# GLA stage start: the first two transposed-key copies move to the vector engine, and the tensor engine enters the stage before the pool engine has finished the gate products

A Trainium2 kernel in raw Bass, reviewed for correctness before it was run.

## The reference

~~~python
import math
import jax, jax.numpy as jnp
from jax import lax
import numpy as np
D_MODEL = 1024
BATCH = 1
SEQ = 128
DEPTH = 2
DEC_BATCH = 1
DEC_SEQ = 512
PAST_LEN = 128
GRID_W = 64
HEAD_DIM = 64
GQA_HEADS = 8
GQA_KV_HEADS = 2
GQA_GROUP = GQA_HEADS // GQA_KV_HEADS
GLA_HEADS = 4
GLA_DK = 64
GLA_DV = 128
GLA_RANK = 16
GLA_TAU = 16.0
GLA_CHUNK = 64
DIFF_HEADS = 4
DIFF_DV = 2 * HEAD_DIM
N_BRANCH = 3
BRANCH_W = 512
FFN_HIDDEN = ((8 * D_MODEL + 3 * 256 - 1) // (3 * 256)) * 256
ROPE_THETA = 10000.0
Q_BLOCK = 128
EPS = 1e-6
SPLIT_SIZES = (
    GQA_HEADS * HEAD_DIM, GQA_KV_HEADS * HEAD_DIM, GQA_KV_HEADS * HEAD_DIM,
    GLA_HEADS * GLA_DK, GLA_HEADS * GLA_DK, GLA_HEADS * GLA_DV, 2 * GLA_RANK, GLA_HEADS * GLA_DV,
    DIFF_HEADS * 2 * HEAD_DIM, DIFF_HEADS * 2 * HEAD_DIM, DIFF_HEADS * DIFF_DV,
    N_BRANCH * D_MODEL,
)
N_IN = sum(SPLIT_SIZES)
kernel_name = 'hybrid_diffusion_gqa_gla_diffattn_step'
def rms_norm(x, g):
    x32 = x.astype(jnp.float32)
    y = x32 * lax.rsqrt(jnp.mean(x32 * x32, axis=-1, keepdims=True) + EPS)
    return (y * g.astype(jnp.float32)).astype(x.dtype)
def split_columns(z):
    points, acc = [], 0
    for s in SPLIT_SIZES[:-1]:
        acc += s
        points.append(acc)
    return jnp.split(z, points, axis=-1)
def axial_rope_angles(n_tokens):
    n_rows = n_tokens // GRID_W
    row = jnp.repeat(jnp.arange(n_rows, dtype=jnp.float32), GRID_W)
    col = jnp.tile(jnp.arange(GRID_W, dtype=jnp.float32), n_rows)
    n_freq = HEAD_DIM // 4
    freqs = ROPE_THETA ** (-jnp.arange(n_freq, dtype=jnp.float32) / n_freq)
    return row[:, None] * freqs, col[:, None] * freqs
def rope_half(x, ang):
    ang = ang.reshape((1, ang.shape[0]) + (1,) * (x.ndim - 3) + (ang.shape[-1],))
    cos, sin = jnp.cos(ang), jnp.sin(ang)
    x1, x2 = jnp.split(x, 2, axis=-1)
    return jnp.concatenate([x1 * cos - x2 * sin, x2 * cos + x1 * sin], axis=-1)
def apply_axial_rope(x, angles):
    ang_row, ang_col = angles
    x32 = x.astype(jnp.float32)
    half = HEAD_DIM // 2
    out = jnp.concatenate([rope_half(x32[..., :half], ang_row), rope_half(x32[..., half:], ang_col)], axis=-1)
    return out.astype(x.dtype)
def sweep_query_blocks(fn, q):
    b, n = q.shape[:2]
    nb = n // Q_BLOCK
    blocks = jnp.moveaxis(q.reshape((b, nb, Q_BLOCK) + q.shape[2:]), 1, 0)
    out = lax.map(fn, blocks)
    return jnp.moveaxis(out, 0, 1).reshape((b, n) + out.shape[3:])
def gqa_block(q, k, v):
    s = jnp.einsum('bqkgd,bskd->bkgqs', q, k).astype(jnp.float32) * (HEAD_DIM ** -0.5)
    p = jax.nn.softmax(s, axis=-1).astype(v.dtype)
    return jnp.einsum('bkgqs,bskd->bqkgd', p, v)
def diff_block(q, k, v, lam):
    s = jnp.einsum('bqhmd,bshmd->bhmqs', q, k).astype(jnp.float32) * (HEAD_DIM ** -0.5)
    p = jax.nn.softmax(s, axis=-1)
    p = p[:, :, 0] - lam * p[:, :, 1]
    return jnp.einsum('bhqs,bshe->bqhe', p.astype(v.dtype), v)
def gla_chunked(q, k, v, log_a, s0):
    b, n, h, dk = q.shape
    dv = v.shape[-1]
    nc = n // GLA_CHUNK
    f32 = jnp.float32
    q = q.astype(f32).reshape(b, nc, GLA_CHUNK, h, dk)
    k = k.astype(f32).reshape(b, nc, GLA_CHUNK, h, dk)
    v = v.astype(f32).reshape(b, nc, GLA_CHUNK, h, dv)
    cum = jnp.cumsum(log_a.astype(f32).reshape(b, nc, GLA_CHUNK, h, dk), axis=2)
    last = cum[:, :, -1]
    q_dec = q * jnp.exp(cum)
    k_inv = k * jnp.exp(-cum)
    k_to_end = k * jnp.exp(last[:, :, None] - cum)
    mask = jnp.tril(jnp.ones((GLA_CHUNK, GLA_CHUNK), dtype=bool))
    a = jnp.where(mask, jnp.einsum('bcihd,bcjhd->bchij', q_dec, k_inv), 0.0)
    o_intra = jnp.einsum('bchij,bcjhe->bcihe', a, v)
    ds = jnp.einsum('bcjhd,bcjhe->bchde', k_to_end, v)
    def step(s, inp):
        decay, d = inp
        return decay[..., None] * s + d, s
    s_final, s_prev = lax.scan(step, s0.astype(f32), (jnp.moveaxis(jnp.exp(last), 1, 0), jnp.moveaxis(ds, 1, 0)))
    s_prev = jnp.moveaxis(s_prev, 0, 1)
    o_inter = jnp.einsum('bcihd,bchde->bcihe', q_dec, s_prev)
    return (o_intra + o_inter).reshape(b, n, h, dv), s_final
def gla_bidirectional(q, k, v, log_a, s0):
    o_f, s_f = gla_chunked(q, k, v, log_a[:, :, 0], s0[:, 0])
    flip = lambda t: jnp.flip(t, axis=1)
    o_b, s_b = gla_chunked(flip(q), flip(k), flip(v), flip(log_a[:, :, 1]), s0[:, 1])
    return o_f + flip(o_b), jnp.stack([s_f, s_b], axis=1)
def token_mixers(h, p, l, angles, ctx):
    b, n = h.shape[:2]
    (gq, gk, gv, lq, lk, lv, lr, lgo, dq, dk, dv, merge) = split_columns(h @ p['w_in'][l])
    gq = rms_norm(gq.reshape(b, n, GQA_HEADS, HEAD_DIM), p['gqa_q_norm'][l])
    gk = rms_norm(gk.reshape(b, n, GQA_KV_HEADS, HEAD_DIM), p['gqa_k_norm'][l])
    gv = gv.reshape(b, n, GQA_KV_HEADS, HEAD_DIM)
    dq = rms_norm(dq.reshape(b, n, DIFF_HEADS, 2, HEAD_DIM), p['diff_q_norm'][l])
    dk = rms_norm(dk.reshape(b, n, DIFF_HEADS, 2, HEAD_DIM), p['diff_k_norm'][l])
    dv = dv.reshape(b, n, DIFF_HEADS, DIFF_DV)
    if angles is not None:
        gq, gk = apply_axial_rope(gq, angles), apply_axial_rope(gk, angles)
        dq, dk = apply_axial_rope(dq, angles), apply_axial_rope(dk, angles)
    if ctx is None:
        gk_all, gv_all, dk_all, dv_all = gk, gv, dk, dv
        s0 = jnp.zeros((b, 2, GLA_HEADS, GLA_DK, GLA_DV), jnp.float32)
    else:
        c_gk, c_gv, c_state, c_dk, c_dv = ctx
        gk_all = jnp.concatenate([gk, c_gk.astype(gk.dtype)], axis=1)
        gv_all = jnp.concatenate([gv, c_gv.astype(gv.dtype)], axis=1)
        dk_all = jnp.concatenate([dk, c_dk.astype(dk.dtype)], axis=1)
        dv_all = jnp.concatenate([dv, c_dv.astype(dv.dtype)], axis=1)
        s0 = c_state
    gqa_out = sweep_query_blocks(lambda qb: gqa_block(qb, gk_all, gv_all),
                                 gq.reshape(b, n, GQA_KV_HEADS, GQA_GROUP, HEAD_DIM)).reshape(b, n, BRANCH_W)
    lq = lq.reshape(b, n, GLA_HEADS, GLA_DK) * (GLA_DK ** -0.5)
    lk = lk.reshape(b, n, GLA_HEADS, GLA_DK)
    lv = lv.reshape(b, n, GLA_HEADS, GLA_DV)
    z = jnp.einsum('bnzr,zrf->bnzf', lr.reshape(b, n, 2, GLA_RANK), p['gla_alpha_up'][l]) + p['gla_alpha_bias'][l]
    log_a = (jax.nn.log_sigmoid(z.astype(jnp.float32)) / GLA_TAU).reshape(b, n, 2, GLA_HEADS, GLA_DK)
    o_gla, s_new = gla_bidirectional(lq, lk, lv, log_a, s0)
    gla_out = rms_norm(o_gla.astype(h.dtype), p['gla_out_norm'][l]) * jax.nn.silu(lgo.reshape(b, n, GLA_HEADS, GLA_DV))
    gla_out = gla_out.reshape(b, n, BRANCH_W)
    lam_init = 0.8 - 0.6 * math.exp(-0.3 * l)
    lp = p['diff_lambda'][l].astype(jnp.float32)
    lam = jnp.exp(jnp.sum(lp[0] * lp[1])) - jnp.exp(jnp.sum(lp[2] * lp[3])) + lam_init
    d_out = sweep_query_blocks(lambda qb: diff_block(qb, dk_all, dv_all, lam), dq)
    diff_out = (rms_norm(d_out, p['diff_sub_norm'][l]) * (1.0 - lam_init)).reshape(b, n, BRANCH_W)
    outs = jnp.stack([gqa_out, gla_out, diff_out], axis=2)
    y = jnp.einsum('bnie,ied->bnid', outs, p['w_branch'][l])
    gates = jax.nn.sigmoid(merge.reshape(b, n, N_BRANCH, D_MODEL))
    mixed = jnp.sum(gates * y, axis=2) @ p['w_out'][l]
    return mixed, (gk, gv, s_new.astype(h.dtype), dk, dv)
def layer(x, cond, p, l, angles, ctx):
    mod = jax.nn.silu(cond) @ p['w_mod'][l] + p['b_mod'][l]
    sh1, sc1, g1, sh2, sc2, g2 = jnp.split(mod, 6, axis=-1)
    h = rms_norm(x, p['norm1'][l]) * (1.0 + sc1) + sh1
    mixed, ctx_out = token_mixers(h, p, l, angles, ctx)
    x = x + g1 * mixed
    h = rms_norm(x, p['norm2'][l]) * (1.0 + sc2) + sh2
    a, u = jnp.split(h @ p['w_ffn_in'][l], 2, axis=-1)
    x = x + g2 * ((jax.nn.silu(a) * u) @ p['w_ffn_out'][l])
    return x, ctx_out
def setup_inputs(seed: int = 0) -> dict:
    key = jax.random.key(seed)
    ks = jax.random.split(key, 32)
    nrm = lambda k, shape, s=1.0: jax.random.normal(k, shape, jnp.float32) * s
    gain = lambda k, shape: 1.0 + 0.02 * jax.random.normal(k, shape, jnp.float32)
    return {
        'x_prompt': nrm(ks[0], (BATCH, SEQ, D_MODEL)),
        'x_sample': nrm(ks[1], (DEC_BATCH, DEC_SEQ, D_MODEL)),
        'c': nrm(ks[2], (DEC_BATCH, D_MODEL)),
        'cache_gqa_k': nrm(ks[3], (DEC_BATCH, DEPTH, PAST_LEN, GQA_KV_HEADS, HEAD_DIM)),
        'cache_gqa_v': nrm(ks[4], (DEC_BATCH, DEPTH, PAST_LEN, GQA_KV_HEADS, HEAD_DIM)),
        'state_gla': nrm(ks[5], (DEC_BATCH, DEPTH, 2, GLA_HEADS, GLA_DK, GLA_DV)),
        'cache_diff_k': nrm(ks[6], (DEC_BATCH, DEPTH, PAST_LEN, DIFF_HEADS, 2, HEAD_DIM)),
        'cache_diff_v': nrm(ks[7], (DEC_BATCH, DEPTH, PAST_LEN, DIFF_HEADS, DIFF_DV)),
        'c_ctx': nrm(ks[8], (D_MODEL,)),
        'w_mod': nrm(ks[9], (DEPTH, D_MODEL, 6 * D_MODEL), 0.5 * D_MODEL ** -0.5),
        'b_mod': nrm(ks[10], (DEPTH, 6 * D_MODEL), 0.01),
        'norm1': gain(ks[11], (DEPTH, D_MODEL)),
        'norm2': gain(ks[12], (DEPTH, D_MODEL)),
        'w_in': nrm(ks[13], (DEPTH, D_MODEL, N_IN), D_MODEL ** -0.5),
        'gqa_q_norm': gain(ks[14], (DEPTH, HEAD_DIM)),
        'gqa_k_norm': gain(ks[15], (DEPTH, HEAD_DIM)),
        'gla_alpha_up': nrm(ks[16], (DEPTH, 2, GLA_RANK, GLA_HEADS * GLA_DK), GLA_RANK ** -0.5),
        'gla_alpha_bias': nrm(ks[17], (DEPTH, 2, GLA_HEADS * GLA_DK), 0.1),
        'gla_out_norm': gain(ks[18], (DEPTH, GLA_DV)),
        'diff_q_norm': gain(ks[19], (DEPTH, HEAD_DIM)),
        'diff_k_norm': gain(ks[20], (DEPTH, HEAD_DIM)),
        'diff_lambda': nrm(ks[21], (DEPTH, 4, HEAD_DIM), 0.1),
        'diff_sub_norm': gain(ks[22], (DEPTH, DIFF_DV)),
        'w_branch': nrm(ks[23], (DEPTH, N_BRANCH, BRANCH_W, D_MODEL), BRANCH_W ** -0.5),
        'w_out': nrm(ks[24], (DEPTH, D_MODEL, D_MODEL), D_MODEL ** -0.5),
        'w_ffn_in': nrm(ks[25], (DEPTH, D_MODEL, 2 * FFN_HIDDEN), D_MODEL ** -0.5),
        'w_ffn_out': nrm(ks[26], (DEPTH, FFN_HIDDEN, D_MODEL), FFN_HIDDEN ** -0.5),
    }
def reference(x_prompt, x_sample, c, cache_gqa_k, cache_gqa_v, state_gla, cache_diff_k, cache_diff_v,
              c_ctx, w_mod, b_mod, norm1, norm2, w_in, gqa_q_norm, gqa_k_norm, gla_alpha_up, gla_alpha_bias,
              gla_out_norm, diff_q_norm, diff_k_norm, diff_lambda, diff_sub_norm, w_branch, w_out,
              w_ffn_in, w_ffn_out):
    p = {
        'w_mod': w_mod, 'b_mod': b_mod, 'norm1': norm1, 'norm2': norm2, 'w_in': w_in,
        'gqa_q_norm': gqa_q_norm, 'gqa_k_norm': gqa_k_norm, 'gla_alpha_up': gla_alpha_up,
        'gla_alpha_bias': gla_alpha_bias, 'gla_out_norm': gla_out_norm, 'diff_q_norm': diff_q_norm,
        'diff_k_norm': diff_k_norm, 'diff_lambda': diff_lambda, 'diff_sub_norm': diff_sub_norm,
        'w_branch': w_branch, 'w_out': w_out, 'w_ffn_in': w_ffn_in, 'w_ffn_out': w_ffn_out,
    }
    y_prompt = x_prompt
    cond_ctx = c_ctx[None, None, :]
    ctx_tensors = []
    for l in range(DEPTH):
        y_prompt, ctx_t = layer(y_prompt, cond_ctx, p, l, None, None)
        ctx_tensors.append(ctx_t)
    new_gqa_k = jnp.stack([t[0] for t in ctx_tensors], axis=1)
    new_gqa_v = jnp.stack([t[1] for t in ctx_tensors], axis=1)
    new_state_gla = jnp.stack([t[2] for t in ctx_tensors], axis=1)
    new_diff_k = jnp.stack([t[3] for t in ctx_tensors], axis=1)
    new_diff_v = jnp.stack([t[4] for t in ctx_tensors], axis=1)
    angles = axial_rope_angles(x_sample.shape[1])
    y_sample = x_sample
    cond_lat = c[:, None, :]
    for l in range(DEPTH):
        ctx = (cache_gqa_k[:, l], cache_gqa_v[:, l], state_gla[:, l], cache_diff_k[:, l], cache_diff_v[:, l])
        y_sample, _ = layer(y_sample, cond_lat, p, l, angles, ctx)
    return (y_prompt, y_sample, new_gqa_k, new_gqa_v, new_state_gla, new_diff_k, new_diff_v)
_drawn_inputs = setup_inputs
def setup_inputs(seed=0):
    import zlib
    import numpy as np
    out = dict(_drawn_inputs(seed))
    spreads = {}
    factors = {'cache_gqa_k': 8.0,
     'cache_gqa_v': 7.8,
     'state_gla': 8.0,
     'norm2': 6.828,
     'gqa_q_norm': 8.0,
     'gqa_k_norm': 7.666,
     'gla_out_norm': 22.955,
     'diff_q_norm': 8.0,
     'diff_k_norm': 2.916,
     'diff_lambda': 3.588,
     'diff_sub_norm': 30.863,
     'cache_diff_k': 8.0,
     'cache_diff_v': 8.0}
    for name, (base, spread) in spreads.items():
        noise = np.random.default_rng([zlib.crc32(name.encode()), seed]).standard_normal(out[name].shape)
        drawn = base * np.exp(spread * noise) if base else spread * noise
        out[name] = __import__('jax').numpy.asarray(drawn.astype(out[name].dtype))
    for name, factor in factors.items():
        out[name] = (out[name] * factor).astype(out[name].dtype)
    return out
~~~

## The kernel before

This version passed the check below.

Parts that the change does not touch are left out, as marked.

~~~python
import math
from contextlib import ExitStack, contextmanager
import numpy as np
import concourse.bass as bass
from concourse import mybir
F32 = mybir.dt.float32
F32R = mybir.dt.float32r
I32 = mybir.dt.int32
ACT = mybir.ActivationFunctionType
ALU = mybir.AluOpType
AX = mybir.AxisListType
ds = bass.ds
P = 128
D = 1024
KT = D // P
DEPTH = 2
SEQ, DEC, PAST = 128, 512, 128
TT = (SEQ + DEC) // P
CTX = TT - 1
HALF = 320
TILE_AT = [0, 128, 384, 512, 256]
POS = [0, 1, 3, 4, 2]
T = 2 * HALF
HD = 64
BW = 512
RANK = 16
TAU = 16.0
CH = 64
NCH = T // CH
FF = 2816
FT = FF // P
EPS = 1e-6
SLAB = 2048
BLK = 512
W256 = 256
MG = 32
C_GQ, C_GK, C_GV, C_LQ, C_LK, C_LV, C_LR, C_LGO, C_DQ, C_DK, C_DV, C_MG = (
    0, 512, 640, 768, 1024, 1280, 1792, 1824, 2336, 2848, 3360, 3872)
K_ID, K_ONE, K_LAM = 0, 128, 258
K_COLS = 264
G_MF, G_MB, G_CM, G_COLS = 0, 128, 256, 256 + T
RING = 10
ROW_BANK = [0, 1, 2, 3, 4, 5, 6, 7, 0, 1]
ROW_BACK = [2, 2, 10, 10, 10, 10, 10, 10, 8, 8]
# ... lines 45 to 75 left out
SOFTWARE_DMA = ("small_params",)
class Stages:
    def __init__(self, nc, ctx):
        self.nc, self.ctx, self.sem_sets, self.turn, self.sems = nc, ctx, ([], []), 0, {}
        self.whole, self.last_matmul, self.stage, self.early, self.open = None, None, 0, (), ()
        self.near = {engine: ctx.enter_context(nc.semaphore(f"near_{engine}")) for engine in ("pool", "act")}
        self.nears = {"pool": 0, "act": 0}
        self.ended = {engine: ctx.enter_context(nc.semaphore(f"ended_{engine}")) for engine in ("sp", "pool", "act", "dve")}
# ... lines 84 to 134 left out
        self.g_s = [at(f"g_s{u}", [P, NCH, P], 5120 * u) for u in range(4)]
        self.g_ker = at("g_ker", [P, 4, TT, P], x0 + 51200)
        self.g_am = at("g_am", [P, 2, 2, 2, P], x1 + 10240)
        self.g_au = at("g_au", [32, 2, 256], x1 + 14336)
# ... lines 139 to 195 left out
        self.ps = ctx.enter_context(nc.psum_tensor("ps", [P, 8, 512], F32))
    def at(self, name, shape, offset, dt=F32):
        return self.nc.alloc_sbuf_tensor_at(name, shape, dt, offset=16512 + offset)
    def sem(self, name):
        if name not in self.sems:
            pool, used = self.sem_sets[self.turn], len(self.sems) - sum(n in SOFTWARE_DMA for n in self.sems)
            if name in SOFTWARE_DMA:
                self.sems[name] = self.ctx.enter_context(self.nc.semaphore(name))
                return self.sems[name]
            if len(pool) == used:
                pool.append(self.ctx.enter_context(self.nc.semaphore(f"set{self.turn}_{used}")))
# ... lines 207 to 209 left out
    def block(self):
        yield self.whole
        if self.last_matmul is not None:
            self.border()
    def border(self):
        self.stage += 1
        k, ended = self.stage, self.ended
        matmuls, count, early = self.sem(self.last_matmul[0]), self.last_matmul[1], self.early
        used = [s.num for s in self.sems.values()]
        @self.whole.sync
# ... lines 220 to 241 left out
        def _(pe):
            for engine in ("pool", "dve", "act"):
                if engine not in early:
                    pe.wait_ge(ended[engine], k)
                elif engine in self.near:
                    pe.wait_ge(self.near[engine], self.nears[engine])
        self.sems, self.last_matmul, self.turn, self.early, self.open = {}, None, 1 - self.turn, (), early
    def near_end(self, eng, name):
        eng.sem_inc(self.near[name], 1)
        self.nears[name] += 1
# ... lines 252 to 380 left out
UNITS = [(hp, dr) for hp in range(2) for dr in range(2)]
# ... lines 382 to 397 left out
def gate_abs(nc, m, act, u, pair):
# ... lines 399 to 401 left out
    if u == 3:
        act.wait_ge(m.sem("gate_exp"), 4)
        act.wait_ge(m.sem("to_end"), 1)
    nc.scalar.activation(halves(b[:, :]), m.ps[:, 2 * pair:2 * pair + 2, 0:HALF], ACT.Abs, bias=m.g_ab[:, dr, hp:hp + 1]
                         ).then_inc(m.sem("tile_copied"), 1)
# ... lines 407 to 420 left out
def gate_exps(nc, m, act, u):
# ... lines 422 to 429 left out
    nc.scalar.activation(m.g_dec[:, u, :], b[:, :].rearrange("p (c t) -> p c t", t=CH)[:, :, last].
                         rearrange("p c t -> p (c t)"), ACT.Exp, scale=1.0 / TAU).then_inc(m.sem("gate_exp"), 1)
    act.wait_ge(m.sem("to_end"), u + 1)
    nc.scalar.activation(ke, ke, ACT.Exp, scale=1.0 / TAU).then_inc(m.sem("gate_exp"), 1)
def gate_subtract(nc, m, pool, u):
# ... lines 435 to 437 left out
def gate_to_end(nc, m, pool, u):
# ... lines 439 to 442 left out
    nc.gpsimd.tensor_tensor(ke.rearrange("p (c t) -> p c t", t=CH), cum[:, :, last].broadcast_to([P, NCH, CH]), cum,
                            ALU.subtract).then_inc(m.sem("to_end"), 1)
def gate_scale(nc, m, pool, u):
    hp, dr = UNITS[u]
# ... lines 447 to 450 left out
    pool.wait_ge(m.sem("gate_exp"), 4 * u + 4)
    nc.gpsimd.tensor_tensor(ke, m.lT[:, 2 + hp, :], ke, ALU.mult).then_inc(done, 1)
    nc.gpsimd.tensor_tensor(qd, m.lT[:, hp, :], eq, ALU.mult).then_inc(done, 1)
    if dr == 1:
        pool.wait_ge(done, 3 * u + 1)
    nc.gpsimd.tensor_tensor(ki, m.lT[:, 2 + hp, :], ek, ALU.mult).then_inc(done, 1)
def attention_slabs():
    WIDE = 512
    return [(C_GQ, WIDE, 0), (C_GQ, WIDE, 1), (C_DQ, WIDE, 0), (C_DQ, WIDE, 1), (C_GK, W256, 1),
            (C_DK, WIDE, 0), (C_DK, WIDE, 1), (C_DV, WIDE, 0), (C_DV, WIDE, 1)]
def raw_slot(s):
    return (s + 1) % 2
def load_attention_slab(sp, m, d, L, s, sem):
    c0, cols, part = attention_slabs()[s]
    load_w_rows(sp, m, d, L, c0, cols, part, raw_slot(s), sem)
def spill_x(sp, m, d):
    sp.dma_start(d["x_spill"], flat(m.xT[:, :, :])).then_inc(m.sem("x_spilled"), 16)
def gla(nc, m, d, L, ahead):
    run = [list(range(0, 7)) + [8, 9], list(range(7, 0, -1)) + [9, 8]]
    blank = [8, 9]
    def ds_at(idx, rows=slice(0, P)):
        tt, half = idx // 2, idx % 2
        return m.ps[rows, 2, half * P:(half + 1) * P] if tt == CTX else m.ps[rows, half, tt * P:(tt + 1) * P]
    m.last_matmul, m.early = ("q_half_done", 10), ("act",)
    with m.block() as block:
        @block.sync
        def _(sp):
            def store(u):
                hp, dr = UNITS[u]
                sp.wait_ge(m.sem("state_done"), u + 1)
                sp.dma_start(d["new_state_gla"][0, ds(L, 1), dr, 2 * hp:2 * hp + 2, :, :].
                             rearrange("a h k e -> (a h k) e"), m.g_s[u][:, blank[dr], :]
                             ).then_inc(m.sem("state_out"), 16)
            for s in range(ahead):
                sp.sem_inc(m.sem(f"slab_loaded{s}"), 16)
            for s in range(ahead, 2):
                load_attention_slab(sp, m, d, L, s, m.sem(f"slab_loaded{s}"))
            for u, (hp, dr) in enumerate(UNITS):
                sp.dma_start(m.g_s[u][:, (0, 7)[dr], :],
                             d["state_gla"][0, ds(L, 1), dr, 2 * hp:2 * hp + 2, :, :].
                             rearrange("a h k e -> (a h k) e")).then_inc(m.sem(f"state_in{u}"), 16)
            for s in (2, 3):
                sp.wait_ge(m.sem("slab_low"), s - 1)
                load_attention_slab(sp, m, d, L, s, m.sem(f"slab_loaded{s}"))
            sp.wait_ge(m.sem("ds_done"), 4)
            sp.dma_start(m.r_tab[:, :, :, :], d["const_rope"]).then_inc(m.sem("rope_tables"), 16)
            for u in range(4):
                store(u)
            sp.wait_ge(m.sem("slab_loaded3"), 16)
            sp.wait_ge(m.sem("state_out"), 64)
        @block.gpsimd
        def _(pool):
            lg = m.lg[:, :, :].rearrange("p t (h c) -> p (t h) c", c=P)
            pool.wait_ge(m.sem("slab_low"), 2)
            nc.gpsimd.tensor_tensor(lg, lg, m.g_on[:, :].unsqueeze(1).broadcast_to([P, 20, P]), ALU.mult
                                    ).then_inc(m.sem("lg_gained"), 1)
            pool.wait_ge(m.sem("ds_done"), 4)
            pool.wait_ge(m.sem("rope_tables"), 16)
            for kind in range(4):
                w = m.gains[:, L, kind, :].unsqueeze(1).broadcast_to([P, TT, HD])
                nc.gpsimd.tensor_tensor(m.r_c[:, kind, :, :], m.r_tab[:, 0, :, :], w, ALU.mult).then_inc(m.sem("tables"), 1)
                nc.gpsimd.tensor_tensor(m.r_s[:, kind, :, :], m.r_tab[:, 1, :, :], w, ALU.mult).then_inc(m.sem("tables"), 1)
            pool.wait_ge(m.sem("tables"), 8)
        @block.scalar
        def _(act):
            def ker_rows(u):
                act.wait_ge(m.sem("ke_turned"), u + 1)
                nc.scalar.activation(m.g_ker[:, u, :, :].rearrange("p t c -> p (t c)"),
                                     m.ps[:, 2 * u:2 * u + 2, :].rearrange("p b c -> p (b c)")[:, 0:T], ACT.Copy
                                     ).then_inc(m.sem("ke_rows"), 1)
            def slab_high(s):
                act.wait_ge(m.sem(f"slab_loaded{s}"), 16)
                if s >= 2:
                    act.wait_ge(m.sem("q_half_done"), 8)
                nc.scalar.activation(m.wH[:, s % 2, :], m.raw[:, raw_slot(s), :], ACT.Copy).then_inc(m.sem("slab_high"), 1)
            def q_rows(tt):
                act.wait_ge(m.sem("q_half_done"), 2 * tt + 2 if tt < 3 else 6 + tt)
                nc.scalar.activation(m.rq[:, 0:4, tt, :], m.ps[:, 1 if tt == 4 else 3, :].rearrange("p (b c) -> p b c", c=P), ACT.Copy
                                     ).then_inc(m.sem("q_copied"), 1)
            def squares(hp, tt):
                act.wait_ge(m.sem("o_summed"), 5 * hp + tt + 1)
                for hh in range(2):
                    g, n = 10 * hp + 2 * tt + hh, 10 * hp + 2 * tt + hh
                    if n >= 2:
                        act.wait_ge(m.sem("o_squared"), n - 1)
                    nc.scalar.activation(m.g_sq[:, hh, :], m.glr[:, tt, (2 * hp + hh) * P:(2 * hp + hh + 1) * P], ACT.Square,
                                         accum_out=m.g_st[:, g:g + 1]).then_inc(m.sem("o_squared"), 1)
            def std(hp):
                half = slice(10 * hp, 10 * hp + 10)
                act.wait_ge(m.sem("o_squared"), 10 * hp + 10)
                nc.scalar.activation(m.g_st[:, 20:40][:, half], m.g_st[:, half], ACT.Sqrt, scale=1.0 / P,
                                     bias=m.cst[:, K_LAM + 4:K_LAM + 5]).then_inc(m.sem("o_std"), 1)
            slab_high(0)
            ker_rows(0)
            ker_rows(1)
            ker_rows(2)
            ker_rows(3)
            slab_high(1)
            q_rows(0)
            for a in range(2 * TT):
                if a in (1, 3):
                    q_rows((a + 1) // 2)
                squares(a // TT, a % TT)
                if a % TT == TT - 1:
                    std(a // TT)
            slab_high(2)
            m.near_end(act, "act")
            q_rows(3)
            q_rows(4)
        @block.tensor
        def _(pe):
            for u in range(4):
                if u == 2 + L:
                    m.all_ended(pe)
                for tt in range(TT):
                    last = nc.tensor.transpose(m.ps[:, 2 * u + tt // 4, (tt % 4) * P:(tt % 4 + 1) * P],
                                               tok(unit_buffers(m, u)[2], tt), m.cst[:, K_ID:K_ID + P])
                last.then_inc(m.sem("ke_turned"), 1)
            def state_steps(u):
                hp, _ = UNITS[u]
                pe.wait_ge(m.sem("ke_rows"), max(2, u + 1))
                if u:
                    pe.wait_ge(m.sem("state_done"), u)
                for idx in [8, 0, 1, 2, 3, 4, 5, 6, 7, 9]:
                    tt, half = idx // 2, idx % 2
                    if idx == 9:
                        pe.wait_ge(m.sem("ds_first"), u + 1)
                    for hh in range(2):
                        last = nc.tensor.matmul(ds_at(idx, slice(64 * hh, 64 * hh + 64)),
                                                m.g_ker[64 * half:64 * half + 64, u, tt, 64 * hh:64 * hh + 64],
                                                m.lv[64 * half:64 * half + 64, tt, (2 * hp + hh) * P:(2 * hp + hh + 1) * P],
                                                start=True, stop=True)
                    if idx == 8:
                        last.then_inc(m.sem("ds_first"), 1)
                last.then_inc(m.sem("ds_done"), 1)
            def scores(a):
                hp, tt = a // TT, a % TT
                pe.wait_ge(m.sem("ke_rows"), 4)
                if a >= 1:
                    pe.wait_ge(m.sem("a_masked"), a)
                for dr in range(2):
                    qd, ki, *_ = unit_buffers(m, 2 * hp + dr)
                    for hh in range(2):
                        h = slice(64 * hh, 64 * hh + 64)
                        last = nc.tensor.matmul(m.ps[:, 6 + hh, dr * P:(dr + 1) * P], tok(ki[h, :], tt), tok(qd[h, :], tt),
                                                start=True, stop=True)
                last.then_inc(m.sem("a_done"), 1)
            def outputs(a):
                hp, tt = a // TT, a % TT
                pe.wait_ge(m.sem("a_masked"), a + 1)
                pe.wait_ge(m.sem("state_done"), 2 * hp + 2)
                if a >= 1:
                    pe.wait_ge(m.sem("o_summed"), a)
                for hh in range(2):
                    for dr in range(2):
                        nc.tensor.matmul(m.ps[:, 4 + hh, 0:P], m.g_am[:, a % 2, hh, dr, :],
                                         m.lv[:, tt, (2 * hp + hh) * P:(2 * hp + hh + 1) * P],
                                         start=(dr == 0), stop=False, skip_group_check=True)
                for dr in range(2):
                    qd = unit_buffers(m, 2 * hp + dr)[0]
                    for turn in range(2):
                        for hh in range(2):
                            half = (hh + turn) % 2
                            idx = 2 * tt + half
                            if idx == blank[dr]:
                                continue
                            q = chunk_pos(idx) * CH
                            last = nc.tensor.matmul(m.ps[64 * half:64 * half + 64, 4 + hh, 0:P],
                                                    qd[64 * hh:64 * hh + 64, q:q + CH],
                                                    m.g_s[2 * hp + dr][64 * hh:64 * hh + 64, idx, :],
                                                    start=False, stop=(dr == 1), skip_group_check=True)
                last.then_inc(m.sem("o_done"), 1)
            def q_half(tt, part):
                if tt == 0:
                    pe.wait_ge(m.sem("slab_low"), part + 1)
                if part == 0:
                    if tt == 0:
                        pe.wait_ge(m.sem("ke_rows"), 2)
                    elif tt == 4:
                        pe.wait_ge(m.sem("state_done"), 4)
                    else:
                        pe.wait_ge(m.sem("q_copied"), tt)
                wh, wl = (w[:, part, :].rearrange("p (k c) -> p k c", c=512) for w in (m.wH, m.wL))
                row_part(nc, m, wh, wl, tt, 1 if tt == 4 else 3, 512, part).then_inc(m.sem("q_half_done"), 1)
            state_steps(0)
            scores(0)
            q_half(0, 0)
            state_steps(1)
            q_half(0, 1)
            for a in range(2 * TT):
                if a + 1 < 2 * TT:
                    scores(a + 1)
                if a < 4:
                    q_half(1 + a // 2, a % 2)
                elif a == 6:
                    q_half(3, 0)
                outputs(a)
                if a == 0:
# ... lines 649 to 655 left out
        def _(dve):
# ... lines 657 to 685 left out
            def out(a):
                hp, tt = a // TT, a % TT
                dve.wait_ge(m.sem("o_done"), a + 1)
                nc.vector.tensor_copy(m.glr[:, tt, hp * 256:(hp + 1) * 256].rearrange("p (h c) -> p h c", h=2),
                                      m.ps[:, 4:6, 0:P]).then_inc(m.sem("o_summed"), 1)
            def slab_low(s):
                dve.wait_ge(m.sem("slab_high"), s + 1)
                nc.vector.tensor_tensor(m.wL[:, s % 2, :], m.raw[:, raw_slot(s), :], m.wH[:, s % 2, :].bitcast(F32),
                                        ALU.subtract).then_inc(m.sem("slab_low"), 1)
            def inverse(hp):
                dve.wait_ge(m.sem("o_std"), hp + 1)
                return order.step(nc.vector.reciprocal(m.g_st[:, 40 + 10 * hp:50 + 10 * hp],
                                                       m.g_st[:, 20 + 10 * hp:30 + 10 * hp]))
            def gate(hp, tt):
                for hh in range(2):
                    c = slice((2 * hp + hh) * P, (2 * hp + hh + 1) * P)
                    g = 40 + 10 * hp + 2 * tt + hh
                    order.step(nc.vector.scalar_tensor_tensor(out=m.glr[:, tt, c], in0=m.glr[:, tt, c],
                                                              scalar=m.g_st[:, g:g + 1], in1=m.lg[:, tt, c],
                                                              op0=ALU.mult, op1=ALU.mult))
            slab_low(0)
            chain(0, range(9))
            mask(0)
            slab_low(1)
            chain(1, range(9))
            for a in range(2 * TT):
                if a + 1 < 2 * TT:
                    mask(a + 1)
                if a == 1:
                    chain(2, range(0, 5))
                elif a == 2:
                    chain(2, range(5, 9))
                elif a == 3:
                    chain(3, range(0, 5))
                elif a == 4:
                    chain(3, range(5, 9))
                if a == 6:
                    dve.wait_ge(m.sem("lg_gained"), 1)
                    done = inverse(0)
                    dve.wait_ge(*done)
                if a >= 6:
                    gate(0, a - 6)
                out(a)
            gate(0, 4)
            done = inverse(1)
            dve.wait_ge(*done)
            for tt in range(TT):
                gate(1, tt)
            slab_low(2)
def project_attention(nc, m, d, L):
    slabs = attention_slabs()
# ... lines 737 to 746 left out
    turn_at, add_at = (8, 1), 8
    more = L + 1 < DEPTH
    turns = {3: [(c, m.rq, c, TT, 0, 1 + c // 2) for c in range(4)],
             4: [(3 + c, m.rq, 4 + c, TT, 0, 3) for c in range(2)],
# ... lines 751 to 753 left out
    def consumed(s):
        if slabs[s][2] == 0:
            return m.sem("half_done"), sum(part == 0 for _, _, part in slabs[:s + 1])
        return m.sem("tile_done"), 5 * group[s] + 5
    m.last_matmul, m.early = ("tile_done", 5 * group[n - 1] + 5), ("act",)
    with m.block() as block:
        @block.sync
        def _(sp):
# ... lines 762 to 776 left out
            for j in (10, 11):
                sp.wait_ge(m.sem("mod_used"), j - 1)
                load_mod(j)
            if more:
                sp.wait_ge(m.sem("low_ready"), n)
                for j in range(2):
# ... lines 783 to 790 left out
            sp.wait_ge(m.sem("caches"), 6 * 16)
            if more:
                for j in range(2):
                    sp.wait_ge(m.sem(f"attention_mod{j}"), 16)
        @block.scalar
        def _(act):
# ... lines 797 to 836 left out
            for s in range(begin, n):
                if begin < s < n - 1:
                    high(s + 1)
                for tt in range(TT):
# ... lines 841 to 843 left out
                    if (s, tt) == (n - 1, TT - 1):
                        act.wait_ge(m.sem("tile_copied"), t)
                        act.wait_ge(m.sem("turned_copied"), turn)
                        m.near_end(act, "act")
                    if slabs[s][2]:
                        act.wait_ge(m.sem("tile_done"), t + 1)
# ... lines 850 to 970 left out
KEYS = [[0, 1, 2, 3, TT], [TT, 0, 1, 2, 3]]
def attention(nc, m, d, L, nxt):
    more = L + 1 < DEPTH
    steps = []
    for qt in range(CTX):
# ... lines 976 to 978 left out
    S = len(steps)
# ... lines 980 to 982 left out
    parts_of = {"gqa": 2, "diff": 1, "ctx gqa": 1, "ctx diff": 1}
    pairs = 4 if more else 0
    mod_at = {6 * p - 2: p for p in range(1, pairs)}
    turn_at = {6 * p - 1: p // 2 for p in range(1, pairs, 2)}
# ... lines 987 to 991 left out
    of_step.append([])
    if more:
        add_chunk(0, 0, None, 0, "act")
    first_mods = of_step.pop()
# ... lines 996 to 1018 left out
    def turned(s):
        return done_of(max(c for c in of_step[s] if chunks[c][1]))
    def bank(c):
        return m.ps[:, 6 + c % 2, :]
# ... lines 1023 to 1030 left out
    def quad_st(s):
        kind, _, j = steps[s]
        return m.a_q[:, (0 if kind == "ctx gqa" else 2) + j // 2, :]
    m.last_matmul, m.early = ("chunk_done", done_of(len(chunks) - 1)), ("pool", "act", "dve")
    with m.block() as block:
        @block.sync
        def _(sp):
# ... lines 1038 to 1042 left out
            for j in range(2 * pairs):
# ... lines 1044 to 1049 left out
                if j == 3:
                    store_values(sp)
            if not more:
                store_values(sp)
            for j in range(2):
                next_load(sp, m, nxt, j, *(("slab_used", 2 * pairs - 3 + j) if more else ()))
            next_loaded(sp, m, nxt)
            sp.wait_ge(m.sem("v_stored"), 32)
# ... lines 1058 to 1156 left out
        def _(pool):
            m.near_end(pool, "pool")
            for s, (kind, qt, j) in enumerate(steps):
                if kind in ("diff", "ctx diff"):
# ... lines 1161 to 1165 left out
        def _(act):
            m.near_end(act, "act")
            def exp(s, half):
                if half == 0:
# ... lines 1170 to 1223 left out
        def _(dve):
            order = Signal(m.sem("dve_order"))
            def maximum(s):
                dve.wait_ge(m.sem("scores"), s + 1)
                if steps[s][1] < CTX:
                    ins = nc.vector.tensor_reduce(m.a_st[:, s, 0:2], both(s), AX.X, ALU.max, negate=True)
                else:
                    ins = nc.vector.tensor_reduce(quad_st(s)[:, 0:4].rearrange("p (b j) -> p b j", b=2), quad(s),
                                                  AX.X, ALU.max, negate=True)
                ins.then_inc(m.sem("maximum"), 1)
            def weigh(s):
# ... lines 1235 to 1312 left out
            order.step(affine(nc, m, dve, order, L, 1))
            if more:
                dve.wait_ge(*freed(max(turn_chunk.values())))
                order.step(affine(nc, m, dve, order, L + 1, 0))
def add_gated(nc, m, k, gate_col, pair, signal):
# ... lines 1318 to 1332 left out
OUT, IN, SEVEN, BACK, COLS, ROWS = "w_out", "w_ffn_in", "w_ffn_in by seven", "w_ffn_out", "w_in columns", "w_in rows"
# ... lines 1334 to 1341 left out
def number_tiles(slabs, norms):
# ... lines 1343 to 1366 left out
    for x in bank:
        old = [y for y in bank if bank[y] // 2 == bank[x] // 2 - 4]
        before[x] = max(old) if old else None
    return tiles, z_tiles, norm_tile, t, {x: bank[x] % 8 for x in bank}, before
def slabs_ahead(slabs):
    ahead, split = [], 1
    for n, slab in enumerate(slabs):
        first = list(range(split, min(n + 2, len(slabs))))
        split = max(split, n + 2)
        second = [split] if z_after(slab) and split < len(slabs) else []
        split += len(second)
# ... lines 1378 to 1426 left out
                     allow_slow_non_contiguous=True).then_inc(ld, 16)
def zero_gla(pool, m):
    pool.memset(m.g_au[:, :, :], 0.0).then_inc(m.sem("au_zero"), 1)
    pool.memset(m.g_am[:, :, :, :, :], 0.0).then_inc(m.sem("am_zero"), 1)
def copy_gla_tile(nc, m, act, slab, c, bank, done):
    kind, _, _, s = slab
    act.wait_ge(m.sem("tile_done"), done)
    if kind == ROWS:
        dst = m.lv if s < 2 else m.lg
        nc.scalar.activation(dst[:, c, :], m.ps[:, bank, :], ACT.Copy if s < 2 else ACT.Silu
                             ).then_inc(m.sem("tile_copied"), 1)
    else:
        nc.scalar.activation(halves(m.lr[:, :] if s == 4 else m.lT[:, s + c, :]), m.ps[:, bank:bank + 2, 0:HALF], ACT.Copy,
                             scale=(HD ** -0.5 if s == 0 else 1.0)).then_inc(m.sem("tile_copied"), 1)
def pool_gates(nc, m, pool):
    for first in (0, 2):
        for u in (first, first + 1):
            gate_subtract(nc, m, pool, u)
        for u in (first, first + 1):
            gate_to_end(nc, m, pool, u)
        for u in (first, first + 1):
            gate_scale(nc, m, pool, u)
def head(nc, m, d):
    slabs = gla_slabs()
    N = len(slabs)
    at_load = loads_of(slabs)
    order8 = [0, 4, 1, 5, 2, 6, 3, 7]
    tiles, z_tiles, _, total, bank, before = number_tiles(slabs, {})
    lr_copied = tiles[1][0] + 1
    m.last_matmul, m.early = ("tile_done", total), ("act",)
    with m.block() as block:
        @block.sync
        def _(sp):
            def mod(q):
                sp.dma_start(m.head_w[q][:, :, :], k_tiles(d["w_mod"], 0, order8[q] * W256, W256)
                             ).then_inc(m.sem(f"mod_loaded{q}"), 16)
            sp.dma_start(m.cst[:, :], d["const_all"]).then_inc(m.sem("constants"), 16)
            for tt in range(TT):
                src = d["x_sample"][0, tt * P:(tt + 1) * P, :] if tt < CTX else d["x_prompt"][0, :, :]
                sp.dma_start(m.x_in[:, tt, :], src).then_inc(m.sem(f"row{tt}"), 16)
            for q in range(2):
                mod(q)
            load_slab(sp, m, d, 0, 0, slabs[0], m.sem("slab_loaded0"))
            for q in range(2, 8):
                mod(q)
            for n in range(1, N + 1):
                if n == 2:
                    sp.wait_ge(m.sem("slab_used"), 8)
                elif n > 2:
                    if slabs[n - 3][0] == ROWS and slabs[n - 3][3] % 2 == 0:
# ... lines 1477 to 1508 left out
        def _(act):
# ... lines 1510 to 1550 left out
            for n, slab in enumerate(slabs):
# ... lines 1552 to 1558 left out
                for c, t in enumerate(tiles[n]):
                    if t == total - 1:
                        act.wait_ge(m.sem("tile_copied"), t)
                        m.near_end(act, "act")
                    copy_gla_tile(nc, m, act, slab, c, bank[t], t + 1)
                    if slab[0] == ROWS and slab[3] == 1 and c in (1, 3):
# ... lines 1565 to 1656 left out
        def _(pe):
# ... lines 1658 to 1710 left out
            for n in range(1, N):
# ... lines 1712 to 1725 left out
                for u, t in zip(z_after(slabs[n]), z_tiles[n]):
                    pe.wait_ge(m.sem("tile_copied"), max(before[t] + 1, lr_copied))
                    pe.wait_ge(m.sem("gla_params"), 6 * 16)
                    gate_z(nc, m, u, bank[t] // 2).then_inc(m.sem("tile_done"), 1)
A11, A12, A21, A22, S1, S2, S3, S4 = range(8)
FACTOR = {"P1": A11, "P2": A12, "P3": S4, "P4": A22, "P5": S1, "P6": S2, "P7": S3}
BANK = {"P1": 0, "P6": 0, "P7": 0, "P4": 0, "P2": 1, "P5": 2, "P3": 2}
def tail_slabs(more):
    slabs = [(OUT, 0, KT, s) for s in range(4)]
    for f0, nf in ((0, 8), (8, 8), (16, 6)):
        slabs += [(IN if f0 + f < 2 else SEVEN, f0, KT, f) for f in range(nf)]
        slabs += [(BACK, f0, nf, s) for s in range(4)]
    return slabs + (gla_slabs() if more else [])
def load_tail_slab(sp, m, d, L, n, slab, sem):
    kind, f0, nk, s = slab
# ... lines 1741 to 1765 left out
class TailPlan:
    def __init__(self, slabs, norms, turned_slabs=()):
# ... lines 1768 to 1789 left out
        for n, slab in enumerate(slabs):
# ... lines 1791 to 1871 left out
            for u in z_after(slab):
# ... lines 1873 to 1876 left out
                pair, ev = pair + 1, ev + 1
        self.total, self.copied = ev, copied
        at = {key: e for events in self.events for key, e in events.items()}
        self.blocks = [(n, what, half, at[key]) for n, what, half, key in self.blocks]
# ... lines 1881 to 1884 left out
    def due(self, slabs, lead_of_products):
        at, ready = {}, -1
        for b in range(6, len(self.blocks)):
            lead = lead_of_products if slabs[self.blocks[b][0]][0] == SEVEN else 8
            ready = max(ready, self.blocks[b - lead][3]) if b >= lead else -1
            at.setdefault(ready, []).append(b)
        return at
# ... lines 1892 to 1895 left out
def tail(nc, m, d, L):
    more = L + 1 < DEPTH
    slabs = tail_slabs(more)
    N = len(slabs)
    norms = {4: 0}
    if more:
        norms[N - 7] = 1
    turned_slabs = () if more else range(N - 4, N)
    plan = TailPlan(slabs, norms, turned_slabs)
    x_slabs = [range(4), range(N - 11, N - 7)] if more else [range(4)]
    x_freed = [[plan.x_freed[n, c] for n in at for c in range(2)] for at in x_slabs]
    on_act = [1, 2, 3, 5, 6, 7]
# ... lines 1908 to 1912 left out
            count += 1
    seven = [n for n in range(N) if slabs[n][0] == SEVEN]
    def n_x(j, k):
        return (m.n_x0 if k < 4 else m.n_x1)[:, k % 4, :] if j == 0 else m.n_x[:, k % 4, :]
    def used(b):
        return m.sem("tile_done"), plan.blocks[b - 8][3] + 1
    def block_source(b):
        n, what, half, _ = plan.blocks[b]
        if slabs[n][0] != SEVEN:
            return block_raw(m, n, slabs[n], what, half)
        if what in (A11, A12, A22):
            return block_raw(m, n, slabs[n], int(what == A22), int(what != A11))
        if what in (S1, S2):
            return (m.f_s1 if what == S1 else m.f_s2)[:, :].rearrange("p (k c) -> p k c", k=4)
        return ring_block(m.ring_sum, b, 4)
    def summed(b):
        n, what, _, _ = plan.blocks[b]
        if slabs[n][0] != SEVEN or what in (A11, A12, A22):
            return 0
        return 4 * seven.index(n) + {S1: 1, S2: 2, S3: 3, S4: 4}[what]
    m.last_matmul, m.early = (("tile_done", plan.total), ("act",)) if more else (None, ())
    with m.block() as block:
        @block.sync
        def _(sp):
            for j in range(2):
                sp.sem_inc(m.sem(f"slab_loaded{j}"), 16)
            for n in range(2, N):
                sp.wait_ge(m.sem("w_low"), (plan.index(n - 2, A22) if slabs[n - 2][0] == SEVEN else plan.last_block[n - 2]) + 1)
                load_tail_slab(sp, m, d, L + (slabs[n][0] in (COLS, ROWS)), n, slabs[n], m.sem(f"slab_loaded{n % 2}"))
                if n == 3:
                    for j in range(4):
                        sp.dma_start(m.fmod[j][:, :, :], k_tiles(d["w_mod"], L, (20 + j) * W256, W256)
                                     ).then_inc(m.sem(f"mod_loaded{j}"), 16)
                if more and n == N - 4:
                    sp.wait_ge(m.sem("tile_done"), plan.event[N - 7, 1] + 1)
                    load_gla_params(sp, m, d, L + 1)
                    spill_x(sp, m, d)
            if more:
                for s in range(2):
                    sp.wait_ge(m.sem("w_low"), plan.last_block[N - 2 + s] + 1)
                    load_attention_slab(sp, m, d, L + 1, s, m.sem("attention_slabs"))
# ... lines 1954 to 1965 left out
        def _(pool):
# ... lines 1967 to 1981 left out
            norm(0)
            if more:
                norm(1)
                pool.wait_ge(m.sem("tile_done"), plan.event[N - 7, 1] + 1)
# ... lines 1986 to 1988 left out
        def _(act):
# ... lines 1990 to 2051 left out
            for n, slab in enumerate(slabs):
# ... lines 2053 to 2099 left out
                else:
                    for (_, c), event in events.items():
                        if kind == COLS or s % 2:
                            if event == plan.total - 1:
                                act.wait_ge(m.sem("tile_copied"), plan.copied - 1)
                                m.near_end(act, "act")
                            copy_gla_tile(nc, m, act, slab, c, plan.banks[n, c][0], event + 1)
                            if kind == ROWS and s == 1 and c in (1, 3):
# ... lines 2108 to 2304 left out
        def _(pe):
# ... lines 2306 to 2389 left out
            for n, slab in enumerate(slabs):
# ... lines 2391 to 2423 left out
                else:
                    aH, aL = (m.gH, m.gL) if kind == BACK else (m.hH, m.hL)
                    for c in range(len(plan.events[n])):
# ... lines 2427 to 2432 left out
                        if n in turned_slabs:
                            for k in range(0 if s == 1 and c == 0 else 2 * s + c - 1, 2 * s + c):
                                turn(k)
                    if n == N - 1 and not more:
                        turn(KT - 1)
                for u, _, _, pair in plan.z[n]:
# ... lines 2439 to 2442 left out
SPLIT_AHEAD = 6
PRODUCT_ORDER = ["P1", "P2", "P6", "P5", "P7", "b0", "P4", "P3", "b1"]
PLAIN_GATES = 2
class MergePlan:
# ... lines 2447 to 2477 left out
    def due(self, lead):
        at, ready = {}, -1
        for b in range(4, len(self.blocks)):
            ready = max(ready, self.blocks[b - lead][1]) if b >= 8 else -1
            at.setdefault(ready, []).append(b)
        return at
def merge_block(buf, b, nk=4):
    return buf[(b + 2) % 8][:, 0:nk * P].rearrange("p (k c) -> p k c", k=nk)
def merge(nc, m, d, L, nxt):
# ... lines 2487 to 2524 left out
    def used(b):
        return m.sem("tile_done"), plan.blocks[b - 8][1] + 1
    m.last_matmul = "out_done", 1
    with m.block() as block:
        @block.sync
# ... lines 2530 to 2923 left out
OUTS = [("y_prompt", (1, SEQ, D)), ("y_sample", (1, DEC, D)), ("new_gqa_k", (1, DEPTH, SEQ, 2, HD)),
        ("new_gqa_v", (1, DEPTH, SEQ, 2, HD)), ("new_state_gla", (1, DEPTH, 2, 4, HD, P)),
        ("new_diff_k", (1, DEPTH, SEQ, 4, 2, HD)), ("new_diff_v", (1, DEPTH, SEQ, 4, P))]
def kernel(**inputs):
# ... lines 2928 to 2931 left out
    for name, a in {**inputs, **constants()}.items():
        a = np.ascontiguousarray(a)
        arrays[f"in_{name}"] = a
        d[name] = nc.dram_tensor(f"in_{name}", a.shape, F32, kind="ExternalInput").ap()
    for name, shape in OUTS:
        d[name] = nc.dram_tensor(f"out_{name}", shape, F32, kind="ExternalOutput").ap()
    d["x_spill"] = nc.dram_tensor("x_spill", (P, KT * T), F32, kind="Internal").ap()
# ... lines 2939 to 2942 left out
~~~

## The change

The change shortens the hand-over from `head` and `tail` into `gla`. The pool engine now signals `near_end` before its last two `gate_scale` calls, so the tensor engine can start transposing the first decayed keys while the pool finishes the remaining products. The copies of units 0 and 1 out of PSUM move from the scalar engine to the vector engine under a new semaphore, `first_ke_rows`, so the two engines evacuate the four transposes in parallel. `slab_low(1)` is also moved ahead of `mask(0)`, so that the second attention slab is split sooner.

~~~diff
--- before.py
+++ after.py
@@ -467,8 +467,10 @@
     sp.dma_start(d["x_spill"], flat(m.xT[:, :, :])).then_inc(m.sem("x_spilled"), 16)
 def gla(nc, m, d, L, ahead):
     run = [list(range(0, 7)) + [8, 9], list(range(7, 0, -1)) + [9, 8]]
     blank = [8, 9]
+    def ke_source(u):
+        return m.ps[:, 2 * u:2 * u + 2, :].rearrange("p b c -> p (b c)")[:, 0:T]
     def ds_at(idx, rows=slice(0, P)):
         tt, half = idx // 2, idx % 2
         return m.ps[rows, 2, half * P:(half + 1) * P] if tt == CTX else m.ps[rows, half, tt * P:(tt + 1) * P]
     m.last_matmul, m.early = ("q_half_done", 10), ("act",)
@@ -514,10 +516,9 @@
         @block.scalar
         def _(act):
             def ker_rows(u):
                 act.wait_ge(m.sem("ke_turned"), u + 1)
-                nc.scalar.activation(m.g_ker[:, u, :, :].rearrange("p t c -> p (t c)"),
-                                     m.ps[:, 2 * u:2 * u + 2, :].rearrange("p b c -> p (b c)")[:, 0:T], ACT.Copy
+                nc.scalar.activation(m.g_ker[:, u, :, :].rearrange("p t c -> p (t c)"), ke_source(u), ACT.Copy
                                      ).then_inc(m.sem("ke_rows"), 1)
             def slab_high(s):
                 act.wait_ge(m.sem(f"slab_loaded{s}"), 16)
                 if s >= 2:
@@ -540,10 +541,8 @@
                 act.wait_ge(m.sem("o_squared"), 10 * hp + 10)
                 nc.scalar.activation(m.g_st[:, 20:40][:, half], m.g_st[:, half], ACT.Sqrt, scale=1.0 / P,
                                      bias=m.cst[:, K_LAM + 4:K_LAM + 5]).then_inc(m.sem("o_std"), 1)
             slab_high(0)
-            ker_rows(0)
-            ker_rows(1)
             ker_rows(2)
             ker_rows(3)
             slab_high(1)
             q_rows(0)
@@ -567,9 +566,11 @@
                                                tok(unit_buffers(m, u)[2], tt), m.cst[:, K_ID:K_ID + P])
                 last.then_inc(m.sem("ke_turned"), 1)
             def state_steps(u):
                 hp, _ = UNITS[u]
-                pe.wait_ge(m.sem("ke_rows"), max(2, u + 1))
+                pe.wait_ge(m.sem("first_ke_rows"), 2)
+                if u >= 2:
+                    pe.wait_ge(m.sem("ke_rows"), u - 1)
                 if u:
                     pe.wait_ge(m.sem("state_done"), u)
                 for idx in [8, 0, 1, 2, 3, 4, 5, 6, 7, 9]:
                     tt, half = idx // 2, idx % 2
@@ -584,9 +585,9 @@
                         last.then_inc(m.sem("ds_first"), 1)
                 last.then_inc(m.sem("ds_done"), 1)
             def scores(a):
                 hp, tt = a // TT, a % TT
-                pe.wait_ge(m.sem("ke_rows"), 4)
+                pe.wait_ge(m.sem("ke_rows"), 2)
                 if a >= 1:
                     pe.wait_ge(m.sem("a_masked"), a)
                 for dr in range(2):
                     qd, ki, *_ = unit_buffers(m, 2 * hp + dr)
@@ -624,9 +625,9 @@
                 if tt == 0:
                     pe.wait_ge(m.sem("slab_low"), part + 1)
                 if part == 0:
                     if tt == 0:
-                        pe.wait_ge(m.sem("ke_rows"), 2)
+                        pe.wait_ge(m.sem("first_ke_rows"), 2)
                     elif tt == 4:
                         pe.wait_ge(m.sem("state_done"), 4)
                     else:
                         pe.wait_ge(m.sem("q_copied"), tt)
@@ -702,12 +703,16 @@
                     g = 40 + 10 * hp + 2 * tt + hh
                     order.step(nc.vector.scalar_tensor_tensor(out=m.glr[:, tt, c], in0=m.glr[:, tt, c],
                                                               scalar=m.g_st[:, g:g + 1], in1=m.lg[:, tt, c],
                                                               op0=ALU.mult, op1=ALU.mult))
+            for u in range(2):
+                dve.wait_ge(m.sem("ke_turned"), u + 1)
+                nc.vector.tensor_copy(m.g_ker[:, u, :, :].rearrange("p t c -> p (t c)"), ke_source(u)
+                                      ).then_inc(m.sem("first_ke_rows"), 1)
             slab_low(0)
             chain(0, range(9))
+            slab_low(1)
             mask(0)
-            slab_low(1)
             chain(1, range(9))
             for a in range(2 * TT):
                 if a + 1 < 2 * TT:
                     mask(a + 1)
@@ -1443,8 +1448,11 @@
         for u in (first, first + 1):
             gate_subtract(nc, m, pool, u)
         for u in (first, first + 1):
             gate_to_end(nc, m, pool, u)
+        if first:
+            pool.wait_ge(m.sem("to_end"), 4)
+            m.near_end(pool, "pool")
         for u in (first, first + 1):
             gate_scale(nc, m, pool, u)
 def head(nc, m, d):
     slabs = gla_slabs()
@@ -1452,9 +1460,9 @@
     at_load = loads_of(slabs)
     order8 = [0, 4, 1, 5, 2, 6, 3, 7]
     tiles, z_tiles, _, total, bank, before = number_tiles(slabs, {})
     lr_copied = tiles[1][0] + 1
-    m.last_matmul, m.early = ("tile_done", total), ("act",)
+    m.last_matmul, m.early = ("tile_done", total), ("act", "pool")
     with m.block() as block:
         @block.sync
         def _(sp):
             def mod(q):
@@ -1929,9 +1937,9 @@
         n, what, _, _ = plan.blocks[b]
         if slabs[n][0] != SEVEN or what in (A11, A12, A22):
             return 0
         return 4 * seven.index(n) + {S1: 1, S2: 2, S3: 3, S4: 4}[what]
-    m.last_matmul, m.early = (("tile_done", plan.total), ("act",)) if more else (None, ())
+    m.last_matmul, m.early = (("tile_done", plan.total), ("act", "pool")) if more else (None, ())
     with m.block() as block:
         @block.sync
         def _(sp):
             for j in range(2):
~~~

## The check

The check is the build for the chip, then a run in the instruction-level simulator with its race detector on. The run must end, and the outputs must be finite and agree with the reference within bounds. The ways it can end:

A. it passes
B. a data race: two accesses to the same memory (SBUF, PSUM or DRAM) that nothing orders, a PSUM bank conflict among them
C. a semaphore race: a wait that different increments can meet, or an increment or clear that is not ordered with a wait and can change what the wait sees
D. deadlock or hang: instructions wait on each other for ever, whether the build finds the cycle, the simulator stops, or the run times out
E. NaN or inf turns up in an output or on the way
F. wrong values: finite, but they differ from the reference by more than the check allows
G. a read of memory that was never written or still holds another tile's data, or an access out of bounds
H. the build refuses the kernel: no space, an operand or instruction that the hardware rules do not allow, or a check of the builder such as low-precision accumulation
I. the chip stops the program with an error

## The review, before the run

**Early start of PE against the pool's `gate_scale` (least trusted).** `border` makes PE wait on `ended[engine]` for engines outside `early`, and only on `near[engine]` for those inside it that are in `self.near`. With `("act", "pool")`, PE enters `gla` once the pool reaches `m.near_end(pool, "pool")`. In `pool_gates` that point lies before `gate_scale` of units 2 and 3.

The wait `to_end >= 4` covers `gate_to_end(3)`. That call follows `gate_scale(0)` and `gate_scale(1)` in pool order, so the keys of units 0 and 1 are final. The keys of units 2 and 3 are not. `nc.gpsimd.tensor_tensor(ke, m.lT[:, 2 + hp, :], ke, ALU.mult)` still has to rewrite them in place.

The first work of PE in `gla` is four groups of transposes that read `tok(unit_buffers(m, u)[2], tt)`, which is `ke`. The only later guard is `if u == 2 + L: m.all_ended(pe)`.

- L = 0, after `head`: the guard falls before u = 2. PE reads units 0 and 1 early, and both are complete. Safe.
- L = 1, after `tail` of layer 0: the guard falls before u = 3. PE transposes u = 0, 1 and 2 with only the near signal, and unit 2 is not yet ordered.

The old version was safe because `pool` was not in `early`, so `ended["pool"]` covered all four keys. The `2 + L` guard then had to cover only the late scalar copy, probably because of the bank it reads. It was not moved when the pool became early.

Other paths that could order the L = 1 read do not help on the visible code:
- The near signal of `act` follows `tile_copied`, which counts scalar copies.
- `gate_exps` waits for `to_end`, which the pool raises before `gate_scale(2)`.
- `ended["dve"]` follows vector work, and no visible vector step consumes a `gate_scale` result.
- Inside the transpose loop there is no wait on the `done` semaphore of `gate_scale`.

So the pool's read-modify-write of unit 2's `ke` and PE's transpose of it are unordered. If PE wins, it transposes the exponential without the key factor, and the values are wrong too.

**Later reads of units 2 and 3.** `qd` and `ki` are used by `scores` and `outputs` for hp = 1. Both come after the whole transpose loop, hence after `all_ended`. Safe.

**`first_ke_rows`.** The vector engine raises it twice, after `ke_turned` 1 and 2. `state_steps` and `q_half(0, 0)` wait for 2. This orders the read of banks 0 to 3 before PE rewrites them, and the writes of `g_ker[:, 0:2]` before the matmuls read them. Safe.

**`ke_rows`.** It now counts only units 2 and 3. `state_steps(2)` waits for 1, `state_steps(3)` for 2 and `scores` for 2, so banks 4 to 7 are free before use. Every visible wait was renumbered. A hidden wait for 4 would hang, but none is visible.

**PSUM banks.** The vector engine reads banks 0-1 and then 2-3, while the scalar engine reads 4-5 and 6-7. The pairs are disjoint, and each read follows its own transpose group.

**Deadlock.** `slab_low(1)` needs `slab_high` at 2. The scalar engine gets there after `ker_rows(2)` and `ker_rows(3)`, which need only the transposes. Nothing there needs `mask(0)`. `q_half(0, 1)` needs `slab_low` at 2 and now gets it sooner. No cycle.

**Near counts.** The pool raises its near signal in `head`, attention 0, `tail` 0 and attention 1. PE waits for 1, 2, 3 and 4 at those borders. `project_attention` and `merge` leave the pool out of `early`. The last `tail` uses `()` and, with no next layer, has no gates to compute.

**Shapes and dtypes.** `ke_source(u)` is the same 640-column fp32 view the scalar copy used, and `g_ker` is fp32. A vector copy with one PSUM input is legal and changes no numerics.

Chances: A 12%, B 74%, C 2%, D 4%, E 1%, F 5%, G 1%, H 1%, I 0%.

Forecast: B.

## The result

The version failed with a data race.

~~~text
RaceCondition: Single-core race (core 0)
READ(u5_101) without proper synchronization with prior op WRITE(u5_101) which is Pool instruction #114, but this READ is only synchronized with Pool instructions through #113.
Prior Instruction I-8660 :  PL TensorTensor wait:S[set1_21]>=12 out=[dt.float32@u5_101_set:[[640, 128], [1, 640]]] in=[dt.float32@lT_95_set+1920:[[2560, 128], [1, 640]], dt.float32@u5_101_set:[[640, 128], [1, 640]]] op=AluOpType.mult  update:S[set1_20]++1
Current Instruction I-15792 :  PE Matmult out=[dt.float32@ps_set+2048:[[4096, 128], [1, 128]]] in=[dt.float32@cst_55_set:[[264, 128], [1, 128]], dt.float32@u5_101_set:[[640, 128], [1, 128]]] start_tensor_calc=True stop_tensor_calc=True is_transpose=True tile_size=(128, 128) tile_position=(0, 0) 
~~~

## The repair

A later version passed the same check. Against the failing version:

~~~diff
--- before.py
+++ after.py
@@ -1443,22 +1443,22 @@
     else:
         nc.scalar.activation(halves(m.lr[:, :] if s == 4 else m.lT[:, s + c, :]), m.ps[:, bank:bank + 2, 0:HALF], ACT.Copy,
                              scale=(HD ** -0.5 if s == 0 else 1.0)).then_inc(m.sem("tile_copied"), 1)
 def pool_gates(nc, m, pool):
     for first in (0, 2):
         for u in (first, first + 1):
             gate_subtract(nc, m, pool, u)
         for u in (first, first + 1):
             gate_to_end(nc, m, pool, u)
-        if first:
-            pool.wait_ge(m.sem("to_end"), 4)
-            m.near_end(pool, "pool")
         for u in (first, first + 1):
+            if u == 3:
+                pool.wait_ge(m.sem("unit_done"), 3 * 3)
+                m.near_end(pool, "pool")
             gate_scale(nc, m, pool, u)
 def head(nc, m, d):
     slabs = gla_slabs()
     N = len(slabs)
     at_load = loads_of(slabs)
     order8 = [0, 4, 1, 5, 2, 6, 3, 7]
     tiles, z_tiles, _, total, bank, before = number_tiles(slabs, {})
     lr_copied = tiles[1][0] + 1
     m.last_matmul, m.early = ("tile_done", total), ("act", "pool")
~~~

## Why

**The fault.** PE enters `gla` on a signal that the pool raises before it has finished unit 2's keys. In layer 1, PE then transposes those keys before its next guard.

Three lines combine:
- `m.last_matmul, m.early = (("tile_done", plan.total), ("act", "pool")) if more else (None, ())`. At the border, PE no longer waits for `ended["pool"]`, only for `near["pool"]`.
- `m.near_end(pool, "pool")` in `pool_gates`, behind `pool.wait_ge(m.sem("to_end"), 4)` and in front of `gate_scale` of units 2 and 3.
- `if u == 2 + L:` with `m.all_ended(pe)` in the transpose loop. For L = 0 it comes before unit 2. For L = 1 it comes only before unit 3.

**Reading the message.**
- The pool instruction waits for 12. `gate_scale` waits for `4 * u + 4`, which is 12 at u = 2.
- Its first input is `lT` at +1920, which is 3 x 640, so row 3 of `lT`. `m.lT[:, 2 + hp, :]` with hp = 1 gives that row, and `UNITS[2]` is (1, 0).
- It reads and writes `u5_101` and multiplies, so it is `nc.gpsimd.tensor_tensor(ke, m.lT[:, 2 + hp, :], ke, ALU.mult)` of unit 2.
- The PE instruction is a transpose to `ps` + 2048. That is 4 x 512, bank 4 column 0. `2 * u + tt // 4` and `(tt % 4) * P` give u = 2, tt = 0.

The tool does not name the layer. With L = 0, `all_ended` stands directly before this group, so the failing trip is L = 1, entered from `tail` of layer 0. This relies on `all_ended` doing what its name says, since its body is left out.

**The count.** The last visible pool arithmetic before #114 is the subtraction of `gate_to_end(3)`. After it come only the wait on `to_end`, the near signal and `gate_scale(2)`. PE's knowledge therefore stops at the near point, one short of the write, which is "only synchronized with Pool instructions through #113".

**The repair.** The near signal moves into the last loop, under `if u == 3`, behind `pool.wait_ge(m.sem("unit_done"), 3 * 3)`. `gate_scale` raises `done` three times per unit, and taking `done` to be `unit_done`, nine means that units 0, 1 and 2 are complete. PE's early transposes in layer 1 read exactly these three units. Unit 3 stays behind `all_ended`.

The race is cured, not hidden: the read now follows the write through a completed semaphore. The wait matters as well as the move, because it makes the signal follow completed products.

Dropping the wait on `to_end` takes nothing away. The last three of the nine counts come from `gate_scale(2)`, which stands later in the pool's order than the `gate_to_end` calls, and unit 3 has its own guard.

The failing version's other edits stay in the passing one: the vector copies, `first_ke_rows`, the renumbered `ke_rows` waits, the earlier `slab_low(1)` and both `early` tuples. None of them had to be undone: the `tail` tuple is one of the three lines above, but it holds with the near signal in its new place.

**Not settled.**
- Moving the guard to u = 2 in both layers should also order this read. Not run.
- The report names only the pool's write. It does not show whether the scalar engine's exponential of the same keys was already ordered before the read.
- The reason for the guard's `2 + L` is not shown.

## On a chip

Yes, it can do harm: PE could transpose unit 2's keys before or while the pool multiplies them, so the layer-1 GLA state and outputs could be finite but wrong, with no error. This rests on the code and on the Trainium skill ("Trainium Architecture — The Big Picture"), which says that the engines run independently and that unsynchronised access to shared memory is a real hazard. How often the timing would lose was not run.

## The review in hindsight

The review was right in letter, buffer, unit and layer. The deciding step was to put numbers into `if u == 2 + L: m.all_ended(pe)`: "L = 1, after `tail` of layer 0: the guard falls before u = 3. PE transposes u = 0, 1 and 2 with only the near signal". It set this against the place of `near_end` in `pool_gates`, where only units 0 and 1 had been scaled. Taking both layers separately mattered, because the layer-0 path is safe.

One sentence claims a little more than the code shows: "it transposes the exponential without the key factor". The near signal waits only for `to_end`, and the scalar engine's exponential follows `to_end`. Where that exponential stands against the scalar engine's own near signal is in lines left out. PE might read a partly multiplied tile. The forecast does not depend on this.

## What to carry to other kernels

When an engine is moved from a full end-of-stage wait to an early signal, list every buffer that the next stage reads or writes before its later full guard, and check that the earlier stage has finished with each when the signal is raised, or that another wait orders the two. If the guard's position depends on a layer or trip number, do this for each value: here one layer was safe and the other raced. Unless another wait of the reader already covers that work, put an early signal that is a separate `sem_inc`, as in `near_end`, behind a wait on a completion count that covers the last product that the reader needs, or behind an explicit drain; here the repair waits for nine, three for each of three units, not for the count of an earlier step.
